# A change to a kernel

A Trainium2 kernel in raw Bass. Each change is traced through the code before it is run; then its result is given, and at the end why.

## The inputs

From the reference program:

~~~python
D_MODEL = 1024
BATCH = 1
SEQ = 512
DEPTH = 2
N_MIXERS = 2
N_META = 16
N_S5_LAYERS = (DEPTH + N_MIXERS - 1) // N_MIXERS
N_ATTN_LAYERS = DEPTH // N_MIXERS
S5_GROUP = 16
S5_GROUPS = D_MODEL // S5_GROUP
S5_STATE = 64
DT_MIN = 1e-3
DT_MAX = 1e-1
DA_HEADS = 8
DA_HEAD_DIM = D_MODEL // DA_HEADS // 2
DA_V_DIM = 2 * DA_HEAD_DIM
ROPE_THETA = 10000.0
Q_BLOCK = 128
D_FF = 256 * ((int(8 * D_MODEL / 3) + 255) // 256)
CONV_WIDTH = 3
EPS = 1e-6
kernel_name = "hybrid_s5_diffattn_convffn"
~~~

The reference program's inputs, by name, type and shape:

~~~text
x: float32 [1, 512, 1024]
meta_tokens: float32 [16, 1024]
norm_mix_gain: float32 [2, 1024]
norm_ffn_gain: float32 [2, 1024]
s5_a_re: float32 [1, 64, 64]
s5_a_im: float32 [1, 64, 64]
s5_log_dt: float32 [1, 64]
s5_b_re: float32 [1, 64, 64, 16]
s5_b_im: float32 [1, 64, 64, 16]
s5_c_re: float32 [1, 64, 16, 64]
s5_c_im: float32 [1, 64, 16, 64]
s5_d: float32 [1, 1024]
s5_w_glu: float32 [1, 1024, 2048]
s5_b_glu: float32 [1, 2048]
attn_w_qkv: float32 [1, 1024, 3072]
attn_lambda: float32 [1, 4, 64]
attn_subln_gain: float32 [1, 128]
attn_w_o: float32 [1, 1024, 1024]
ffn_w_up: float32 [2, 1024, 5632]
ffn_conv_w: float32 [2, 3, 5632]
ffn_conv_b: float32 [2, 5632]
ffn_w_down: float32 [2, 2816, 1024]
final_norm_gain: float32 [1024]
~~~

## The kernel

This version passes the check below. Parts that the changes do not touch are left out, as marked.

~~~python
import math
from contextlib import ExitStack
import numpy as np
import concourse.bass as bass
from concourse import mybir
F32 = mybir.dt.float32
F32R = mybir.dt.float32r
ACT = mybir.ActivationFunctionType
ALU = mybir.AluOpType
AX = mybir.AxisListType
P = 128
D = 1024
CT = D // P
META = 16
SEQ = 512
L = META + SEQ
FF = 2816
FT = FF // P
EPS = 1e-6
G, NST, GC = 64, 64, 16
T = 8
NK = L // T
BG = P // GC
HEADS, HD = 8, 64
LAMBDA_INIT = 0.8 - 0.6 * math.exp(-0.3 * 1)
CONV_W, CONV_B, GAIN_MIX, GAIN_FFN, B_GLU, SUBLN = 0, 264, 352, 368, 384, 400
PV_COLS = 401
U_GLU, U_UP0, U_DN0, U_QKV, U_WO, U_UP1, U_DN1, U_END = 0, 16, 60, 84, 108, 116, 160, 184
ALL = ((0, 264), (264, 264))
FROM12 = ((12, 258), (270, 258))
FROM16 = ((16, 256), (272, 256))
# ... lines 32 to 39 stand in the diff
TWO_PI = 2.0 * math.pi
# ... lines 41 to 44 left out
FREE = 1
# ... lines 46 to 54 left out
    half = HD // 2
    inv = (10000.0 ** (-np.arange(half, dtype=np.float32) / np.float32(half))).astype(np.float32)
# ... lines 57 to 62 left out
        self.eng, self.sem, self.base, self.k = eng, sem, 0, 0
# ... lines 64 to 67 left out
    def enter(self, i, steps):
        self.start, self.steps = self.base + self.k, steps
        self.base, self.k = i * steps + self.start, 0
    def leave(self, rounds):
        assert self.k == self.steps, (self.k, self.steps)
        self.base, self.k = self.start + rounds * self.steps, 0
def build(nc, inp, out):
    ds = bass.ds
    consts = nc.inline_tensor(shape_constants(), name="shape_constants").ap()
    ctx = ExitStack()
    with ctx:
        def sem(name):
            return ctx.enter_context(nc.semaphore(name))
        top = [0]
        def at(name, shape, dt, offset=None):
            words = int(np.prod(shape[1:]))
            o = top[0] if offset is None else offset
            if offset is None:
                top[0] += -(-words // 8) * 8
            return nc.alloc_sbuf_tensor_at(name, list(shape), dt, offset=WORDS0 + 4 * o)
        hT = at("hT", [P, CT, L], F32)
        O_HG = top[0]
        hgH = at("hgH", [P, CT, L], F32R)
        hgL = at("hgL", [P, CT, L], F32R)
        O_ACTH = top[0]
        actH = at("actH", [P, FT, L], F32R)
        O_ACTL = top[0]
        actL = at("actL", [P, FT, L], F32R)
        raw = at("raw", [P, 2, 8, P], F32)
        wH = at("wH", [P, 4, 8, P], F32R)
        O_WL = top[0]
        wL = at("wL", [P, 4, 8, P], F32R)
        O_WH = O_WL - 4096
        cst = at("cst", [P, 514], F32)
        PV = at("PV", [P, PV_COLS], F32)
        O_SCR = top[0]
        ones = at("ones", [P, P], F32)
        rstd = at("rstd", [P, L], F32)
        acc = at("acc", [P, L], F32)
        sqt = at("sqt", [P, L], F32)
        u = at("u", [P, 2, L + 2], F32)
        cg = at("cg", [P, L], F32)
        cv = at("cv", [P, L], F32)
        vstage = at("vstage", [P, 4, P], F32)
        tiny = at("tiny", [P, 640], F32)
# ... lines 113 to 130 stand in the diff
        AT = att("AT", [P, NT, P])
        Ob = att("Ob", [P, 2, NQ, P])
        On = att("On", [P, NQ, P])
        S0 = att("S0", [META, 2, HEADS, META])
        P0 = att("P0", [META, 2, HEADS, META])
        A0 = att("A0", [META, HEADS, META])
        AT0 = att("AT0", [META, HEADS, META])
# ... lines 138 to 150 stand in the diff
        END = (229344 - WORDS0) // 4
        assert top[0] <= END, (top[0], END)
        ident, swap64, swap32, mask = (cst[:, i * P:(i + 1) * P] for i in range(4))
        sgn, nsgn = cst[:, 512:513], cst[:, 513:514]
        ps = ctx.enter_context(nc.psum_tensor("ps", [P, 8, 512], F32))
        def pspan(slot, spans):
            return ps[:, 2 * slot:2 * slot + 2, 0:spans[0][1]]
# ... lines 158 to 166 stand in the diff
        w_lo = sem("w_lo")
        w_used = sem("w_used")
        glu_w = inp["s5_w_glu"]
        qkv_w, wo_w = inp["attn_w_qkv"], inp["attn_w_o"]
        up_w, down_w = inp["ffn_w_up"], inp["ffn_w_down"]
        def cols(mat, c0, r0=0, nk=8):
            return mat[r0:r0 + nk * P, ds(c0, P)].rearrange("(k p) c -> p k c", p=P)
        def load_unit(sp, n, src, slot, nk=8):
            if not isinstance(n, int) or n >= 2:
                sp.wait_ge(w_lo, n - 1)
            sp.dma_start(raw[:, slot % 2, 0:nk, :], src).then_inc(raw_in[slot % 2], 16)
        def split_hi(act, n, slot, half, nk=8):
            act.wait_ge(raw_in[slot % 2], half * 16 + 16)
            if not isinstance(n, int) or n >= 4:
                act.wait_ge(w_used, n - 3)
            nc.scalar.activation(wH[:, slot, 0:nk], raw[:, slot % 2, 0:nk], ACT.Copy).then_inc(w_hi, 1)
        def split_lo(pool, n, slot, nk=8):
# ... lines 184 to 186 left out
        def unit_products(pe, n, slot, bank, xH, xL, spans, kt0, nk, first, last, ready=None):
# ... lines 188 to 233 left out
        WBT = s5("WBT", [P, BG, P])
# ... lines 235 to 247 left out
        R = s5("R", [P, BG, NK])
# ... lines 249 to 260 left out
        eps_col = tiny[:, 0:1]
# ... lines 262 to 264 left out
        mx, nm, esum = tiny[:, 8:10], tiny[:, 10:12], tiny[:, 12:14]
        ratio = tiny[:, 14:15]
        inv = tiny[:, 16:24].rearrange("p (i c) -> p i c", c=2)
        hsq, hrt, hinv = (tiny[:, 32:36], tiny[:, 24:28]), tiny[:, 40:44], tiny[:, 48:52]
        by_c = lambda t: t.rearrange("p (c h) -> p c h", c=2)
        mx0, sum0, inv0 = by_c(f0[:, 0:16]), by_c(f0[:, 16:32]), by_c(f0[:, 32:48])
        ratio0, sq0, rt0, rinv0 = (f0[:, k:k + 8] for k in (48, 56, 64, 72))
        sub_gain = tiny[:, 56:57]
# ... lines 273 to 309 left out
        zt_ps = sem("zt_ps")
# ... lines 311 to 317 stand in the diff
        hg_hi = [sem(f"hg_hi{i}") for i in range(3)]
        hg_lo = [sem(f"hg_lo{i}") for i in range(3)]
        sq_sum = [sem(f"sq_sum{i}") for i in range(3)]
        stat_ps = [sem(f"stat_ps{i}") for i in range(3)]
        stat_sqrt = [sem(f"stat_sqrt{i}") for i in range(3)]
# ... lines 323 to 342 left out
        cs_in = sem("cs_in")
# ... lines 344 to 347 left out
        rope_sw = sem("rope_sw")
        qk_set = sem("qk_set")
        v_norm = sem("v_norm")
        v_turned = sem("v_turned")
        v_set = sem("v_set")
        mask_set = sem("mask_set")
        head_in = sem("head_in")
        first = sem("first")
        sc_ps = sem("sc_ps")
        max_set = sem("max_set")
        probs_set = sem("probs_set")
        diff_set = sem("diff_set")
        pt_ps = sem("pt_ps")
        at_set = sem("at_set")
        o_ps = sem("o_ps")
        o_set = sem("o_set")
        o_sq = sem("o_sq")
        sub_root = sem("sub_root")
        on_set = sem("on_set")
        ot_ps = sem("ot_ps")
        o_hi = sem("o_hi")
        o_lo = sem("o_lo")
# ... lines 370 to 406 left out
        def _(sp):
# ... lines 408 to 429 left out
            def load_next(b, par):
                sp.wait_ge(xt_ps, b - 1)
                sp.wait_ge(xn_set, b - 1)
# ... lines 433 to 442 left out
            for n in range(2, 16):
# ... lines 444 to 452 stand in the diff
            ffn_loads(sp, 1)
            for t in range(SEQ // P):
                sp.wait_ge(y_out, t + 1)
                sp.dma_start(out[0][t * P:(t + 1) * P, :], ytok[:, t]).then_inc(out_done, 16)
            sp.wait_ge(out_done, 16 * (SEQ // P))
        @block.tensor
        def _(pe):
# ... lines 460 to 582 left out
            def stat_products(i):
                pe.wait_ge(sq_sum[i], CT)
                for b in range(2):
                    mm = nc.tensor.matmul(ps[:, STAT[i] + b, 0:264], ones[:, :], acc[:, 264 * b:264 * b + 264],
                                          start=True, stop=True)
                mm.then_inc(stat_ps[i], 1)
            def hg_ready(i):
                def ready(kt):
                    pe.wait_ge(hg_hi[i], kt + 1)
                    pe.wait_ge(hg_lo[i], kt + 1)
                return ready
# ... lines 594 to 636 left out
            def y_transposes(ct, n, m):
                pe.wait_ge(h_new[3], n + FREE)
# ... lines 639 to 641 left out
                for t in range(SEQ // P):
# ... lines 643 to 729 stand in the diff
                pe.wait_ge(first, 4)
                for h in range(HEADS):
                    mm = nc.tensor.transpose(ps[0:META, 5, h * META:(h + 1) * META], A0[:, h],
                                             ident[0:META, 0:META])
                mm.then_inc(first, 1)
            def first_output():
                pe.wait_ge(first, 6)
                for h in range(HEADS):
                    mm = nc.tensor.matmul(ps[0:META, 6 + h // 4, (h % 4) * P:(h % 4 + 1) * P], AT0[:, h],
                                          vtok[0:META, 0, h * P:(h + 1) * P], start=True, stop=True)
                mm.then_inc(first, 1)
            def first_back():
                pe.wait_ge(first, 10)
# ... lines 743 to 766 stand in the diff
                        pe.wait_ge(first, 13)
                    if kt == HEADS - 1:
                        turn_head(HEADS - 1)
# ... lines 770 to 783 stand in the diff
        def _(act):
            for s in (v_set, y_sqs):
# ... lines 786 to 789 left out
            act.dma_start(gd[:, 0:T], inp["norm_mix_gain"][0].rearrange("(g c) -> g c", c=GC).unsqueeze(1)
                          .broadcast_to([G, T, GC])).then_inc(s_an, 16)
            act.dma_start(gd[:, T], inp["s5_d"][0].rearrange("(g c) -> g c", c=GC)).then_inc(s_an, 16)
            act.dma_start(sm[:, 0], inp["s5_log_dt"].broadcast_to([P, G])).then_inc(s_dt, 16)
# ... lines 794 to 930 left out
            def ffn(l, spans, t0):
# ... lines 932 to 949 left out
                else:
# ... lines 951 to 957 left out
                    act.wait_ge(y_set, CT + 1 + FREE)
                    nc.scalar.activation(yrt, ytot, ACT.Sqrt, bias=eps_col, scale=1.0 / D).then_inc(y_root, 1)
            def out_squares(n):
                act.wait_ge(y_set, n + 1 + FREE)
                for t in range(SEQ // P):
                    if n + t:
                        act.wait_ge(y_sqs, 4 * n + t + FREE)
# ... lines 965 to 1037 stand in the diff
                    for m in range(4):
                        split_hi(act, i * 4 + (U_WO + 4 + m), m, i * 2 + (U_WO // 2 + 2 + m // 2))
                        round_hg(2, i * 4 + m, i * 4 + (GAIN_FFN + 8 + m), (2, i * 4 + (m + 1)))
            glu()
# ... lines 1042 to 1049 stand in the diff
        def _(dve):
# ... lines 1051 to 1252 left out
            def ffn(l, spans, spans_down, t0):
# ... lines 1254 to 1294 left out
                else:
# ... lines 1296 to 1311 left out
                    dve.wait_ge(y_sqs, 4 * CT + FREE)
                    V.tensor_reduce(ytot, ysum.rearrange("p (n t) -> p t n", t=4), AX.X, ALU.add).then_inc(y_set, 1)
                    dve.wait_ge(y_root, 1)
                    link(V.reciprocal(yinv, yrt))
                    dve.wait_ge(y_set, CT + 1 + FREE)
                    for t in range(SEQ // P):
                        V.tensor_scalar(ytok[:, t], ytok[:, t], yinv[:, t:t + 1], None, ALU.mult).then_inc(y_out, 1)
            def y_turned(n, m):
                if m == 0:
                    dve.wait_ge(fgain_in, 16)
                dve.wait_ge(yt_ps, n + 1 + FREE)
# ... lines 1323 to 1400 stand in the diff
                dve.wait_ge(first, 1)
                s0 = ps[0:META, 4:6, 0:HEADS * META].rearrange("p c (h k) -> p c h k", k=META)
                link(V.tensor_reduce(mx0, s0, AX.X, ALU.max))
                V.tensor_tensor(S0[:, :], s0, over(mx0, META), ALU.subtract).then_inc(first, 1)
            def first_difference():
# ... lines 1406 to 1411 left out
                V.tensor_tensor(A0[:, :], A0[:, :], P0[:, 0], ALU.add).then_inc(first, 1)
            def first_copied():
                dve.wait_ge(first, 5)
                V.tensor_copy(AT0[:, :], ps[0:META, 5, 0:HEADS * META]
                              .rearrange("p (h q) -> p h q", q=META)).then_inc(first, 1)
            def first_squares():
# ... lines 1418 to 1421 left out
                V.tensor_reduce(sq0, ON0[:, :], AX.X, ALU.add).then_inc(first, 1)
            def first_norm():
                dve.wait_ge(first, 9)
                link(V.reciprocal(rinv0, rt0))
                V.tensor_tensor(ON0[:, :], O0[:, :], over(rinv0, P), ALU.mult).then_inc(first, 1)
            def first_rest():
# ... lines 1428 to 1461 stand in the diff
                    for m in range(4):
                        n = i * 4 + m
# ... lines 1464 to 1470 stand in the diff
                h = span(hT[:, ds(ct, 1)].rearrange("p a t -> p (a t)"), spans)
                V.tensor_tensor(h, h, pspan(2 + m % 2, spans), ALU.add).then_inc(h_new[1 + 2 * l], 1)
            glu()
            ffn(0, ALL, ALL, 0)
            dve.wait_ge(lam_in, 16)
            t = tiny[:, 384:512].rearrange("p (a b) -> p a b", a=2)
# ... lines 1477 to 1484 stand in the diff
        def _(pool):
# ... lines 1486 to 1585 left out
            def qkv():
                clear_sum(1)
                with pool.Fori(0, 6) as i:
                    for c in range(4):
                        split_lo(pool, i * 4 + (U_QKV + 4 + c), c)
# ... lines 1591 to 1616 left out
~~~

## The check

Each version is built for the chip and then run in the instruction-level simulator with its race detector on. The run must end, and the outputs must be finite and agree with the reference within bounds. A version can fail by a data race, a semaphore race, a deadlock, NaN or inf, wrong values, a read of memory that it has not written, or a refusal by the build. The simulator fills memory that was never written with NaN and refuses most reads of bytes that still belong to an earlier tile.

## Change 1, to the kernel above

~~~diff
--- before.py
+++ after.py
@@ -32,8 +32,7 @@
 TILES = ((0, META),) + tuple((META + P * i, P) for i in range(SEQ // P))
 NT = len(TILES)
 NQ = NT - 1
-CUT = META + 2 * P
-PS_COL = 512 - CUT
+NS = HEADS * NQ
 SCALE = HD ** -0.5
 WORDS0 = 16512
 MAGIC = 1.5 * 2.0 ** 23
@@ -113,18 +112,19 @@
         O_SPARE = top[0]
         cs = at("cs", [P, 2, L], F32, offset=O_SPARE)
         fgain = at("fgain", [P, D], F32, offset=O_SPARE)
-        qk = at("qk", [P, 2 * HEADS, L], F32, offset=O_ACTH)
-        vtok = at("vtok", [P, NT, D], F32, offset=O_ACTH + 2 * HEADS * L)
-        O_OT = O_ACTH + 2 * HEADS * L + NT * D
+        qk = at("qk", [P, 4, L], F32, offset=O_ACTH)
+        qk0 = at("qk0", [P, 2 * HEADS, META], F32, offset=O_ACTH + 4 * L)
+        O_VTOK = O_ACTH + 4 * L + 2 * HEADS * META
+        vtok = at("vtok", [P, NT, D], F32, offset=O_VTOK)
+        O_OT = O_VTOK + NT * D
         oH = at("oH", [P, CT, L], F32R, offset=O_OT)
         oL = at("oL", [P, CT, L], F32R, offset=O_OT + CT * L)
-        assert O_OT + 2 * CT * L <= O_ACTL + FT * L
-        o_att = [O_HG]
+        o_att = [O_OT + 2 * CT * L]
         def att(name, shape, dt=F32):
             t = at(name, shape, dt, offset=o_att[0])
             words = int(np.prod(shape[1:])) * mybir.dt.size(dt) // 4
             o_att[0] += -(-words // 8) * 8
-            assert o_att[0] <= O_ACTH or O_OT < o_att[0] <= O_ACTL + FT * L
+            assert o_att[0] <= O_ACTL + FT * L
             return t
         Pb = att("Pb", [P, 2, L])
         Ab = att("Ab", [P, L])
@@ -138,13 +138,8 @@
         O0 = att("O0", [META, HEADS, P])
         ON0 = att("ON0", [META, HEADS, P])
         f0 = att("f0", [META, 128])
-        o_hg = o_att[0]
-        o_att[0] = O_OT + 2 * CT * L
-        qs = att("qs", [P, L])
-        ks = att("ks", [P, L])
         identB = att("identB", [P, P], mybir.dt.bfloat16)
         maskB = att("maskB", [P, P], mybir.dt.bfloat16)
-        o_att[0] = o_hg
         osq = att("osq", [P, P])
         ytok = at("ytok", [P, SEQ // P, D], F32, offset=O_HG)
         ysq = at("ysq", [P, P], F32, offset=O_HG + 4 * D)
@@ -158,9 +153,25 @@
         def span(ap, spans):
             t0, w = spans[0]
             return ap[:, t0:t0 + 2 * w].rearrange("p (a b) -> p a b", a=2)
-        def score_row(c, nq, nk):
-            return ps[0:nq, 2 * c:2 * c + 2].rearrange("p a b -> p (a b)")[:, PS_COL:PS_COL + nk]
-        turned_row = ps[:, 7:8, :]
+        ps_row = ps[:, :, :].rearrange("p b t -> p (b t)")
+        def score_base(i):
+            return (112, 640) if i == NQ - 1 else (0, 512)
+        def score_row(i, c):
+            b = score_base(i)[c]
+            return ps_row[:, b:b + sum(TILES[i + 1])]
+        def score_rows(i):
+            b0, b1 = score_base(i)
+            return ps_row[:, b0:2 * b1 - b0].rearrange("p (c k) -> p c k", c=2)[:, :, 0:sum(TILES[i + 1])]
+        def probs_at(i):
+            return ps[:, 3, 0:(i + 1) * P], (ps[0:META, 3, 256:384], ps[0:META, 3, 256:384],
+                                             ps[0:META, 3, 384:512], ps[0:META, 2, 128:256])[i]
+        def out_at(i):
+            return ps[:, 3, 384:512] if i < 2 else ps[:, 2, 0:P]
+        def turned(h):
+            return ps[:, 2 if h < HEADS - 2 else h - (HEADS - 2)]
+        vt = u[:, 0, 2:2 + L]
+        def unit_bank(n):
+            return 4 + 2 * (n % 2)
         first_row = ps[:, 7, 0:HEADS * META].rearrange("p (h q) -> p h q", q=META)
         raw_in = [sem(f"raw_in{i}") for i in range(2)]
         w_hi = sem("w_hi")
@@ -311,7 +322,7 @@
         z_hi = sem("z_hi")
         z_lo = sem("z_lo")
         t1_set = sem("t1_set")
-        STAT = (2, 6, 2)
+        STAT = (2, 0, 2)
         glu_sig = sem("glu_sig")
         glu_free = sem("glu_free")
         h_new = [sem(f"h_new{i}") for i in range(4)]
@@ -444,9 +455,8 @@
                 load_unit(sp, n, cols(glu_w[0], (n % 2) * D + (n // 2) * P), n)
             ffn_loads(sp, 0)
             sp.dma_start(cs[:, :].rearrange("p a t -> p (a t)"), consts[:, 514:514 + 2 * L]).then_inc(cs_in, 16)
-            with sp.Fori(0, 6) as i:
-                for c in range(4):
-                    load_unit(sp, i * 4 + (U_QKV + c), cols(qkv_w[0], i * (4 * P) + c * P), c)
+            for n in range(3 * HEADS):
+                load_unit(sp, U_QKV + n, cols(qkv_w[0], (n % 3) * D + (n // 3) * P), n % 4)
             with sp.Fori(0, 2) as i:
                 for c in range(4):
                     load_unit(sp, i * 4 + (U_WO + c), cols(wo_w[0], i * (4 * P) + c * P), c)
@@ -643,87 +653,72 @@
                     mm = nc.tensor.transpose(ps[:, m % 2, t * P:(t + 1) * P],
                                              (cg, cv)[m % 2][:, t * P:(t + 1) * P], ident)
                 mm.then_inc(yt_ps, 1)
-            def qkv():
-                def tile(n, m, ready=None):
-                    unit_products(pe, n + U_QKV, m, 2 * m, hgH, hgL, ALL, 0, 8, True, True, ready)
-                tile(0, 0, hg_ready(1))
-                stat_products(1)
-                tile(1, 1)
-                tile(2, 2)
-                pe.wait_ge(stat_sqrt[1], 1)
-                tile(3, 3)
-                with pe.Fori(0, 3) as i:
-                    for m in range(4):
-                        pe.wait_ge(qk_set, i * 4 + (2 + m + FREE))
-                        tile(i * 4 + (4 + m), m)
-                def v_transposes(n, m):
-                    pe.wait_ge(v_norm, n + FREE)
-                    if m == 0:
-                        pe.wait_ge(qk_set, 2 * HEADS + 1 + FREE)
-                    pe.wait_ge(v_set, (n - 2 if m else n - 1) + FREE)
-                    for t, (t0, tn) in enumerate(TILES):
-                        o = (ps[0:tn, 5 + 2 * (m % 2), 0:P] if t == 0 else
-                             ps[:, 4 + 2 * (m % 2), (t - 1) * P:t * P])
-                        mm = nc.tensor.transpose(o, (cg, cv)[m % 2][:, t0:t0 + tn], ident)
-                    mm.then_inc(v_turned, 1)
-                pe.wait_ge(qk_set, 2 * HEADS - 1 + FREE)
-                with pe.Fori(0, 2) as i:
-                    for m in range(4):
-                        n = i * 4 + m
-                        pe.wait_ge(v_norm, (n - 1 if m else i * 3) + FREE)
-                        unit_products(pe, n + (U_QKV + 2 * HEADS), m, 2 * (m % 2), hgH, hgL, ALL, 0, 8, True, True)
-                        if m:
-                            v_transposes(n, m - 1)
-                    v_transposes(i * 4 + 4, 3)
-            def scores(h, i, n):
+            def unit_part(n, k0, k1):
+                head, j = n // 3, n % 3
+                if k0 == 0:
+                    pe.wait_ge(w_hi, U_QKV + n + 1)
+                    pe.wait_ge(w_lo, U_QKV + n + 1)
+                    if n < 2:
+                        pe.wait_ge(h_new[1], CT - 1 + n + FREE)
+                    elif j == 0:
+                        pe.wait_ge(qk_set, 2 * head + 1 + FREE)
+                    elif j == 1:
+                        pe.wait_ge(v_set, head + FREE)
+                    else:
+                        pe.wait_ge(qk_set, 2 * head + 2 + FREE)
+                for k in range(k0, k1):
+                    if n == 0:
+                        pe.wait_ge(hg_hi[1], k + 1)
+                        pe.wait_ge(hg_lo[1], k + 1)
+                    for w, x, s0, s1 in ((wH, hgH, True, False), (wH, hgL, False, False), (wL, hgH, False, True)):
+                        for b, (t0, tw) in enumerate(ALL):
+                            mm = nc.tensor.matmul(ps[:, unit_bank(n) + b, 0:tw], w[:, n % 4, k, :], x[:, k, t0:t0 + tw],
+                                                  start=k == 0 and s0, stop=k == 7 and s1)
+                if k1 == 8:
+                    mm.then_inc(w_used, 1)
+            def v_transposes(h):
+                pe.wait_ge(v_norm, h + 1 + FREE)
+                bank = unit_bank(3 * h + 2)
+                for t, (t0, tn) in enumerate(TILES):
+                    o = ps[0:tn, bank + 1, 0:P] if t == 0 else ps[:, bank, (t - 1) * P:t * P]
+                    mm = nc.tensor.transpose(o, vt[:, t0:t0 + tn], ident)
+                mm.then_inc(v_turned, 1)
+            def scores(n):
+                h, i = n // NQ, n % NQ
                 q0, nq = TILES[i + 1]
                 nk = q0 + nq
+                if n:
+                    pe.wait_ge(probs_set, n)
+                if i == 0:
+                    pe.wait_ge(qk_set, 2 * h + 3 + FREE)
+                if i == NQ - 1 and h >= 2:
+                    pe.wait_ge(o_lo, h - 1 + FREE)
+                q, k = qk[:, h % 2], qk[:, 2 + h % 2]
                 for c in range(2):
-                    if not isinstance(n, int) or n:
-                        pe.wait_ge(probs_set, n * 2 + (c - 1))
-                    if c == 0 and i == 0:
-                        pe.wait_ge(head_in, h + 1)
+                    base = score_base(i)[c]
                     half = slice(HD * c, HD * c + HD)
-                    pieces = [(0, PS_COL, 0, min(nk, CUT))] + ([(1, -CUT, CUT, nk)] if nk > CUT else [])
-                    for bank, col, a, b in pieces:
-                        nc.tensor.matmul(ps[:, 2 * c + bank, a + col:b + col], qs[half, q0:nk], ks[half, a:b],
+                    pieces = [(0, (400, 384)[c]), ((400, 384)[c], nk)] if i == NQ - 1 else [(0, nk)]
+                    for a, b in pieces:
+                        nc.tensor.matmul(ps_row[:, base + a:base + b], q[half, q0:nk], k[half, a:b],
                                          start=True, stop=b < nk)
-                    nc.tensor.matmul(ps[:, 2 * c + bank, q0 + col:nk + col], identB[:, :], maskB[:, :],
-                                     start=False, stop=True).then_inc(sc_ps, 1)
-            def attend(h, n, i, par, first_head=False, last=False):
-                pe.wait_ge(diff_set, n + 1)
-                for t in (*range(1, i + 2), 0):
-                    k0, kn = TILES[t]
-                    o = ps[0:kn, 6, 0:P] if t == 0 else ps[:, 4, (t - 1) * P:t * P]
-                    mm = nc.tensor.transpose(o, Ab[:, k0:k0 + kn], ident)
-                mm.then_inc(pt_ps, 1)
-                if not (last and i >= NQ - 2):
-                    scores(h + 1 if i >= NQ - 2 else h, (i + 2) % NQ, n + 2)
-                if i == 3 and not first_head:
-                    turn_head(h - 1)
-                pe.wait_ge(o_set, n)
-                pe.wait_ge(at_set, n + 1)
-                for t in (*range(1, i + 2), 0):
-                    kn = TILES[t][1]
-                    mm = nc.tensor.matmul(ps[:, 5, P:2 * P], AT[0:kn, t, :], vtok[0:kn, t, ds(h * P, P)],
-                                          start=t == 1, stop=t == 0)
-                mm.then_inc(o_ps, 1)
+                    mm = nc.tensor.matmul(ps_row[:, base + q0:base + nk], identB[:, :], maskB[:, :],
+                                          start=False, stop=True)
+                mm.then_inc(sc_ps, 1)
             def turn_head(h):
-                pe.wait_ge(first, 13)
                 pe.wait_ge(on_set, h + 1)
                 pe.wait_ge(o_lo, h + FREE)
+                if h >= HEADS - 2:
+                    pe.wait_ge(probs_set, NS)
                 for t in range(NQ):
-                    mm = nc.tensor.transpose(ps[:, 7, t * P:(t + 1) * P], On[:, t], ident)
+                    mm = nc.tensor.transpose(turned(h)[:, t * P:(t + 1) * P], On[:, t], ident)
                 mm.then_inc(ot_ps, 1)
             def first_scores():
-                pe.wait_ge(mask_set, 1)
                 pe.wait_ge(qk_set, 2 * HEADS + 1 + FREE)
-                pe.wait_ge(v_set, HEADS - 1 + FREE)
                 for h in range(HEADS):
                     for c in range(2):
                         half = slice(HD * c, HD * c + HD)
                         o = ps[0:META, 4 + c, h * META:(h + 1) * META]
-                        nc.tensor.matmul(o, qk[half, h, 0:META], qk[half, HEADS + h, 0:META], start=True, stop=False)
+                        nc.tensor.matmul(o, qk0[half, h], qk0[half, HEADS + h], start=True, stop=False)
                         mm = nc.tensor.matmul(o, identB[:, 0:META], maskB[:, 0:META], start=False, stop=True)
                 mm.then_inc(first, 1)
             def first_turned():
@@ -743,24 +738,73 @@
                 for h in range(HEADS):
                     mm = nc.tensor.transpose(ps[:, 7, h * META:(h + 1) * META], ON0[:, h], ident[0:META, 0:META])
                 mm.then_inc(first, 1)
-            def attention():
-                first_scores()
-                pe.wait_ge(v_norm, HEADS + FREE)
-                scores(0, 0, 0)
-                scores(0, 1, 1)
-                first_turned()
-                pe.wait_ge(v_set, HEADS + FREE)
-                first_output()
-                pe.wait_ge(first, 8)
-                for i in range(NQ):
-                    attend(0, i, i, 0, first_head=True)
-                    if i == 2:
-                        first_back()
-                with pe.Fori(0, HEADS // 2 - 1) as h:
-                    for i in range(2 * NQ):
-                        attend(h * 2 + (1 + i // NQ), h * (2 * NQ) + (NQ + i), i % NQ, 1 - i // NQ)
-                for i in range(NQ):
-                    attend(HEADS - 1, (HEADS - 1) * NQ + i, i, 1, last=True)
+            def attend(h, i):
+                n = h * NQ + i
+                q_next, k_next, v_next = 3 * (h + 2), 3 * (h + 1) + 1, 3 * (h + 1) + 2
+                more, more_q = h + 1 < HEADS, h + 2 < HEADS
+                if n:
+                    pe.wait_ge(o_set, n)
+                pe.wait_ge(diff_set, n + 1)
+                for t in (*range(1, i + 2), 0):
+                    k0, kn = TILES[t]
+                    o = probs_at(i)[1] if t == 0 else probs_at(i)[0][:, (t - 1) * P:t * P]
+                    mm = nc.tensor.transpose(o, Ab[:, k0:k0 + kn], ident)
+                mm.then_inc(pt_ps, 1)
+                if n + 2 < NS:
+                    scores(n + 2)
+                if i == 0 and h >= 2:
+                    turn_head(h - 2)
+                if n == NS - 2:
+                    turn_head(HEADS - 2)
+                if i == 0 and more:
+                    unit_part(k_next, 0, 4)
+                elif i == 1 and more:
+                    unit_part(v_next, 0, 3)
+                elif i == 2 and more:
+                    unit_part(v_next, 5, 7)
+                elif i == 3 and more_q:
+                    unit_part(q_next, 1, 5)
+                if n == NS - NQ:
+                    first_turned()
+                if n == NS - NQ + 2:
+                    first_back()
+                if i == 0:
+                    pe.wait_ge(v_set, h + 1 + FREE)
+                pe.wait_ge(at_set, n + 1)
+                for t in (*range(1, i + 2), 0):
+                    kn = TILES[t][1]
+                    mm = nc.tensor.matmul(out_at(i), AT[0:kn, t, :], vtok[0:kn, t, h * P:(h + 1) * P],
+                                          start=t == 1, stop=t == 0)
+                mm.then_inc(o_ps, 1)
+                if i == 0 and more:
+                    unit_part(k_next, 4, 8)
+                elif i == 1 and more:
+                    unit_part(v_next, 3, 5)
+                elif i == 2 and more:
+                    unit_part(v_next, 7, 8)
+                    if more_q:
+                        unit_part(q_next, 0, 1)
+                elif i == 3 and more:
+                    v_transposes(h + 1)
+                    if more_q:
+                        unit_part(q_next, 5, 8)
+                if n == NS - NQ - 2:
+                    first_scores()
+                if n == NS - NQ:
+                    first_output()
+            def qkv_attention():
+                unit_part(0, 0, 8)
+                stat_products(1)
+                unit_part(1, 0, 8)
+                unit_part(2, 0, 8)
+                pe.wait_ge(mask_set, 1)
+                scores(0)
+                unit_part(3, 0, 4)
+                v_transposes(0)
+                scores(1)
+                unit_part(3, 4, 8)
+                for n in range(NS):
+                    attend(n // NQ, n % NQ)
             def out_projection():
                 def ready(kt):
                     if kt == 0:
@@ -770,14 +814,14 @@
                     pe.wait_ge(o_hi, kt + 1)
                     pe.wait_ge(o_lo, kt + 1 + FREE)
                 for n in range(CT):
-                    if n >= 2:
-                        pe.wait_ge(h_new[2], n - 1 + FREE)
-                    unit_products(pe, U_WO + n, n % 4, 2 * (n % 2), oH, oL, ALL, 0, 8, True, True,
+                    if n >= 4:
+                        pe.wait_ge(h_new[2], n - 3 + FREE)
+                    unit_products(pe, U_WO + n, n % 4, 2 * ((n + 2) % 4), oH, oL, ALL, 0, 8, True, True,
                                   ready if n == 0 else None)
+                pe.wait_ge(h_new[2], CT - 2 + FREE)
             glu()
             ffn(0, ALL, ALL)
-            qkv()
-            attention()
+            qkv_attention()
             out_projection()
             ffn(1, FROM12, FROM16)
         @block.scalar
@@ -965,73 +1009,87 @@
                     ins = nc.scalar.activation(ysq[:, :], ps[:, n % 2, t * P:(t + 1) * P], ACT.Square,
                                                accum_out=ysum[:, 4 * n + t:4 * n + t + 1])
                     ins.then_inc(y_sqs, 1)
-            def qkv():
+            def rope_swap(n):
+                r = 2 * (n // 3) + n % 3
+                act.wait_ge(w_used, U_QKV + n + 1)
+                act.wait_ge(qk_set, r + 1 + FREE)
+                for q in range(4):
+                    p = 32 * (q ^ 1)
+                    ins = nc.scalar.activation(span(cg[32 * q:32 * q + 32], ALL),
+                                               ps[p:p + 32, unit_bank(n):unit_bank(n) + 2, 0:264], ACT.Copy)
+                ins.then_inc(rope_sw, 1)
+            def split_next(n):
+                split_hi(act, U_QKV + n + 4, n % 4, (U_QKV + n + 4) // 2)
+            def v_out(h):
+                act.wait_ge(v_turned, h + 1 + FREE)
+                b = unit_bank(3 * h + 2)
+                o = slice(h * P, (h + 1) * P)
+                nc.scalar.activation(vtok[:, 1:NT, o], ps[:, b].rearrange("p (t c) -> p t c", c=P), ACT.Copy)
+                nc.scalar.activation(vtok[0:META, 0:1, o], ps[0:META, b + 1:b + 2, 0:P], ACT.Copy).then_inc(v_set, 1)
+            def exponentials(n):
+                i = n % NQ
+                act.wait_ge(max_set, n + 1)
+                nk = sum(TILES[i + 1])
+                for c in range(2):
+                    ins = nc.scalar.activation(Pb[:, c, 0:nk], score_row(i, c), ACT.Exp, bias=nm[:, c:c + 1],
+                                               scale=SCALE, accum_out=esum[:, c:c + 1])
+                ins.then_inc(probs_set, 1)
+            def attend(h, i):
+                n = h * NQ + i
+                more = h + 1 < HEADS
+                if i < 2 and more:
+                    rope_swap(3 * (h + 1) + i)
+                    split_next(3 * (h + 1) + i)
+                if n + 2 < NS:
+                    exponentials(n + 2)
+                if i == 0 and h:
+                    head_root(h - 1)
+                if i == 0 and h >= 2:
+                    head_out(h - 2)
+                if n == NS - 2:
+                    head_out(HEADS - 2)
+                if n == NS - NQ - 1:
+                    act.wait_ge(first, 2)
+                    nc.scalar.activation(P0[:, :], S0[:, :], ACT.Exp, scale=SCALE).then_inc(first, 1)
+                if n == NS - NQ + 1:
+                    act.wait_ge(first, 8)
+                    nc.scalar.activation(rt0, sq0, ACT.Sqrt, bias=eps_col[0:META], scale=1.0 / P).then_inc(first, 1)
+                if n == NS - NQ + 2:
+                    act.wait_ge(first, 11)
+                    nc.scalar.activation(oH[:, :, 0:META], first_row, ACT.Copy, scale=sub_gain).then_inc(first, 1)
+                act.wait_ge(o_set, n + 1)
+                if n:
+                    act.wait_ge(o_sq, n)
+                nc.scalar.activation(osq[:, :], Ob[:, h % 2, i], ACT.Square,
+                                     accum_out=hsq[h % 2][:, i:i + 1]).then_inc(o_sq, 1)
+                if i == 2 and more:
+                    split_next(3 * (h + 1) + 2)
+                if i == 3 and more:
+                    v_out(h + 1)
+            def head_root(h):
+                act.wait_ge(o_sq, (h + 1) * NQ)
+                nc.scalar.activation(hrt, hsq[h % 2], ACT.Sqrt, bias=eps_col, scale=1.0 / P).then_inc(sub_root, 1)
+            def head_out(h):
+                act.wait_ge(ot_ps, h + 1 + FREE)
+                nc.scalar.activation(oH[:, h, META:L], turned(h), ACT.Copy, scale=sub_gain).then_inc(o_hi, 1)
+            def qkv_attention():
                 root(1)
                 act.wait_ge(w_used, U_QKV)
                 nc.scalar.activation(identB[:, :], ident, ACT.Copy)
                 nc.scalar.activation(maskB[:, :], mask, ACT.Copy).then_inc(mask_set, 1)
-                with act.Fori(0, 4) as i:
-                    for m in range(4):
-                        split_hi(act, i * 4 + (U_QKV + 4 + m), m, i * 2 + (U_QKV // 2 + 2 + m // 2))
-                        act.wait_ge(w_used, i * 4 + (U_QKV + 1 + m))
-                        act.wait_ge(qk_set, i * 4 + (m + 1) + FREE)
-                        for q in range(4):
-                            r = q ^ 1
-                            ins = nc.scalar.activation(span(cg[32 * q:32 * q + 32], ALL),
-                                                       ps[32 * r:32 * r + 32, 2 * m:2 * m + 2, 0:264], ACT.Copy)
-                        ins.then_inc(rope_sw, 1)
-                with act.Fori(0, 2) as i:
-                    for m in range(4):
-                        split_hi(act, i * 4 + (U_QKV + 20 + m), m, i * 2 + (U_QKV // 2 + 10 + m // 2))
-                        act.wait_ge(v_turned, i * 4 + (m + 1) + FREE)
-                        b = 4 + 2 * (m % 2)
-                        o = ds((i * 4 + m) * P, P)
-                        nc.scalar.activation(vtok[:, 1:NT, o], ps[:, b].rearrange("p (t c) -> p t c", c=P), ACT.Copy)
-                        nc.scalar.activation(vtok[0:META, 0:1, o], ps[0:META, b + 1:b + 2, 0:P],
-                                             ACT.Copy).then_inc(v_set, 1)
-            def exponentials(n, i):
-                nk = sum(TILES[i + 1])
-                for c in range(2):
-                    act.wait_ge(max_set, n * 2 + (c + 1))
-                    nc.scalar.activation(Pb[:, c, 0:nk], score_row(c, P, nk), ACT.Exp, bias=nm[:, c:c + 1],
-                                         scale=SCALE, accum_out=esum[:, c:c + 1]).then_inc(probs_set, 1)
-            def attend(h, n, i, par, first_head=False, last=False):
-                if not (last and i >= NQ - 2):
-                    exponentials(n + 2, (i + 2) % NQ)
-                if i == 1 and not first_head:
-                    head_root(h - 1, 1 - par)
-                if i == 3 and not first_head:
-                    head_out(h - 1)
-                act.wait_ge(o_set, n + 1)
-                act.wait_ge(o_sq, n)
-                nc.scalar.activation(osq[:, :], Ob[:, par, i], ACT.Square,
-                                     accum_out=hsq[par][:, i:i + 1]).then_inc(o_sq, 1)
-            def head_root(h, par):
-                act.wait_ge(o_sq, (h + 1) * NQ)
-                nc.scalar.activation(hrt, hsq[par], ACT.Sqrt, bias=eps_col, scale=1.0 / P).then_inc(sub_root, 1)
-            def head_out(h):
-                act.wait_ge(ot_ps, h + 1 + FREE)
-                nc.scalar.activation(oH[:, ds(h, 1), META:L], turned_row, ACT.Copy, scale=sub_gain).then_inc(o_hi, 1)
-            def attention():
+                rope_swap(0)
+                split_next(0)
+                rope_swap(1)
+                split_next(1)
+                split_next(2)
+                exponentials(0)
+                v_out(0)
+                exponentials(1)
+                for n in range(NS):
+                    attend(n // NQ, n % NQ)
+                act.wait_ge(qk_set, 2 * HEADS + 1 + FREE)
                 act.dma_start(fgain[:, :], inp["final_norm_gain"].unsqueeze(0).broadcast_to([P, D])).then_inc(fgain_in, 16)
-                act.wait_ge(w_used, U_WO)
-                act.wait_ge(first, 2)
-                nc.scalar.activation(P0[:, :], S0[:, :], ACT.Exp, scale=SCALE).then_inc(first, 1)
-                exponentials(0, 0)
-                exponentials(1, 1)
-                act.wait_ge(first, 8)
-                nc.scalar.activation(rt0, sq0, ACT.Sqrt, bias=eps_col[0:META], scale=1.0 / P).then_inc(first, 1)
-                for i in range(NQ):
-                    attend(0, i, i, 0, first_head=True)
-                    if i == 2:
-                        act.wait_ge(first, 11)
-                        nc.scalar.activation(oH[:, :, 0:META], first_row, ACT.Copy, scale=sub_gain).then_inc(first, 1)
-                with act.Fori(0, HEADS // 2 - 1) as h:
-                    for i in range(2 * NQ):
-                        attend(h * 2 + (1 + i // NQ), h * (2 * NQ) + (NQ + i), i % NQ, 1 - i // NQ)
-                for i in range(NQ):
-                    attend(HEADS - 1, (HEADS - 1) * NQ + i, i, 1, last=True)
-                head_root(HEADS - 1, 1)
+                head_root(HEADS - 1)
                 head_out(HEADS - 1)
             def out_projection():
                 with act.Fori(0, 2) as i:
@@ -1042,8 +1100,7 @@
             ffn(0, ALL, 0)
             act.wait_ge(lam_sum, 1)
             nc.scalar.activation(lam_e, lam_s, ACT.Exp).then_inc(lam_exp, 1)
-            qkv()
-            attention()
+            qkv_attention()
             out_projection()
             ffn(1, FROM12, META)
         @block.vector
@@ -1323,78 +1380,82 @@
                 V.tensor_tensor(ytok[:, :, ds(n * P, P)], ps[:, m % 2].rearrange("p (t c) -> p t c", c=P),
                                 fgain[:, ds(n * P, P)].unsqueeze(1).broadcast_to([P, SEQ // P, P]),
                                 ALU.mult).then_inc(y_set, 1)
-            def qkv():
-                dve.wait_ge(stat_sqrt[1], 1)
-                dve.wait_ge(cs_in, 16)
-                link(V.reciprocal(rstd[:, :], sqt[:, :]))
-                V.tensor_tensor(cs[:, :], cs[:, :], rstd[:, :].unsqueeze(1).broadcast_to([P, 2, L]),
-                                ALU.mult).then_inc(qk_set, 1)
-                dve.wait_ge(qk_set, 1 + FREE)
-                with dve.Fori(0, 4) as i:
-                    link.enter(i, 4)
-                    for m in range(4):
-                        dve.wait_ge(rope_sw, i * 4 + (m + 1))
-                        V.tensor_tensor(span(cv, ALL), pspan(m, ALL), span(cs[:, 0], ALL), ALU.mult)
-                        link(V.tensor_tensor(cg[:, :], cg[:, :], cs[:, 1], ALU.mult))
-                        V.tensor_tensor(qk[:, ds(i * 4 + m, 1)], cv[:, :].unsqueeze(1), cg[:, :].unsqueeze(1),
-                                        ALU.add).then_inc(qk_set, 1)
-                link.leave(4)
-                dve.wait_ge(qk_set, 2 * HEADS + 1 + FREE)
-                with dve.Fori(0, 2) as i:
-                    for m in range(4):
-                        dve.wait_ge(w_used, i * 4 + (U_QKV + 17 + m))
-                        dve.wait_ge(v_turned, (i * 4 + (m - 1) if m >= 2 else i * 4) + FREE)
-                        V.tensor_tensor(span((cg, cv)[m % 2], ALL), pspan(m % 2, ALL), span(rstd, ALL),
-                                        ALU.mult).then_inc(v_norm, 1)
-            def maxima(n, i, next_head=None):
+            def rope(n):
+                h, j = n // 3, n % 3
+                dve.wait_ge(rope_sw, 2 * h + j + 1)
+                V.tensor_tensor(span(cv, ALL), pspan(unit_bank(n) // 2, ALL), span(cs[:, 0], ALL), ALU.mult)
+                link(V.tensor_tensor(cg[:, :], cg[:, :], cs[:, 1], ALU.mult))
+                V.tensor_tensor(qk[:, 2 * j + h % 2], cv[:, :], cg[:, :], ALU.add)
+                V.tensor_tensor(qk0[:, j * HEADS + h], cv[:, 0:META], cg[:, 0:META], ALU.add).then_inc(qk_set, 1)
+            def norm_v(h):
+                dve.wait_ge(w_used, U_QKV + 3 * h + 3)
+                dve.wait_ge(v_turned, h + FREE)
+                V.tensor_tensor(span(vt, ALL), pspan(unit_bank(3 * h + 2) // 2, ALL), span(rstd, ALL),
+                                ALU.mult).then_inc(v_norm, 1)
+            def maxima(n):
+                dve.wait_ge(sc_ps, n + 1)
+                link(V.tensor_reduce(mx, score_rows(n % NQ), AX.X, ALU.max))
+                V.tensor_scalar(nm, mx, -SCALE, None, ALU.mult).then_inc(max_set, 1)
+            def difference(n):
+                i = n % NQ
                 nk = sum(TILES[i + 1])
-                for c in range(2):
-                    dve.wait_ge(sc_ps, n * 2 + (c + 1))
-                    link(V.tensor_reduce(mx[:, c:c + 1], score_row(c, P, nk), AX.X, ALU.max))
-                    V.tensor_scalar(nm[:, c:c + 1], mx[:, c:c + 1], -SCALE, None, ALU.mult).then_inc(max_set, 1)
-                if next_head is not None:
-                    take_head(next_head)
-            def take_head(h):
-                V.tensor_copy(qs[:, :].unsqueeze(1), qk[:, ds(h, 1)])
-                V.tensor_copy(ks[:, :].unsqueeze(1), qk[:, ds(h + HEADS, 1)]).then_inc(head_in, 1)
-            def difference(n, i):
-                nk = sum(TILES[i + 1])
-                dve.wait_ge(probs_set, n * 2 + 2)
-                if not isinstance(n, int) or n:
+                dve.wait_ge(probs_set, n + 1)
+                if n:
                     dve.wait_ge(pt_ps, n)
                 link(V.reciprocal(inv[:, i], esum))
                 link(V.tensor_scalar(ratio, esum[:, 0:1], inv[:, i, 1:2], nlam, ALU.mult, ALU.mult))
                 V.scalar_tensor_tensor(Ab[:, 0:nk], Pb[:, 1, 0:nk], ratio, Pb[:, 0, 0:nk],
                                        ALU.mult, ALU.add).then_inc(diff_set, 1)
                 dve.wait_ge(diff_set, n + 1)
-            def attend(h, n, i, par, first_head=False, last=False):
+            def attend(h, i):
+                n = h * NQ + i
                 dve.wait_ge(pt_ps, n + 1)
-                dve.wait_ge(o_ps, n)
-                V.tensor_copy(AT[:, 1:i + 2], ps[:, 4].rearrange("p (t q) -> p t q", q=P)[:, 0:i + 1])
-                V.tensor_copy(AT[0:META, 0], ps[0:META, 6, 0:P]).then_inc(at_set, 1)
-                if not (last and i == NQ - 1):
-                    difference(n + 1, (i + 1) % NQ)
-                if not (last and i >= NQ - 2):
-                    maxima(n + 2, (i + 2) % NQ, h + 1 if i == 1 and not last else None)
-                if i == 2 and not first_head:
-                    head_norm(h - 1, 1 - par)
+                if n:
+                    dve.wait_ge(o_ps, n)
+                V.tensor_copy(AT[:, 1:i + 2], probs_at(i)[0].rearrange("p (t q) -> p t q", q=P))
+                V.tensor_copy(AT[0:META, 0], probs_at(i)[1]).then_inc(at_set, 1)
+                if n + 1 < NS:
+                    difference(n + 1)
+                if i < 2 and h + 1 < HEADS:
+                    rope(3 * (h + 1) + i)
+                if i == 3 and h + 1 < HEADS:
+                    norm_v(h + 1)
+                if n == NS - NQ - 1:
+                    first_centred()
+                if n == NS - NQ + 1:
+                    first_squares()
+                if n + 2 < NS:
+                    maxima(n + 2)
+                if i == 1 and h:
+                    head_norm(h - 1)
+                if i == 0 and h >= 2:
+                    head_rest(h - 2)
+                if n == NS - 2:
+                    head_rest(HEADS - 2)
                 dve.wait_ge(o_ps, n + 1)
-                dve.wait_ge(o_sq, n)
-                V.tensor_scalar(Ob[:, par, i], ps[:, 5, P:2 * P], inv[:, i, 0:1], None, ALU.mult).then_inc(o_set, 1)
-                if i == 3 and not first_head:
-                    head_rest(h - 1)
-            def head_norm(h, par):
+                if n:
+                    dve.wait_ge(o_sq, n)
+                V.tensor_scalar(Ob[:, h % 2, i], out_at(i), inv[:, i, 0:1], None, ALU.mult).then_inc(o_set, 1)
+                if n == NS - NQ - 1:
+                    first_difference()
+                if n == NS - NQ:
+                    first_copied()
+                if n == NS - NQ + 1:
+                    first_norm()
+                if n == NS - NQ + 2:
+                    first_rest()
+            def head_norm(h):
                 dve.wait_ge(sub_root, h + 1)
                 dve.wait_ge(o_set, (h + 1) * NQ)
                 dve.wait_ge(ot_ps, h + FREE)
                 link(V.reciprocal(hinv, hrt))
-                V.tensor_tensor(On[:, :], Ob[:, par], hinv.unsqueeze(2).broadcast_to([P, NQ, P]),
+                V.tensor_tensor(On[:, :], Ob[:, h % 2], hinv.unsqueeze(2).broadcast_to([P, NQ, P]),
                                 ALU.mult).then_inc(on_set, 1)
                 dve.wait_ge(on_set, h + 1)
             def head_rest(h):
                 dve.wait_ge(o_hi, h + 1)
-                V.scalar_tensor_tensor(oL[:, ds(h, 1), META:L], turned_row, sub_gain,
-                                       oH[:, ds(h, 1), META:L].bitcast(F32), ALU.mult, ALU.subtract).then_inc(o_lo, 1)
+                V.scalar_tensor_tensor(oL[:, h, META:L], turned(h), sub_gain, oH[:, h, META:L].bitcast(F32),
+                                       ALU.mult, ALU.subtract).then_inc(o_lo, 1)
             def over(t, n):
                 return t.unsqueeze(len(t.shape)).broadcast_to([*t.shape, n])
             def first_centred():
@@ -1428,34 +1489,26 @@
                 dve.wait_ge(first, 12)
                 V.scalar_tensor_tensor(oL[:, :, 0:META], first_row, sub_gain, oH[:, :, 0:META].bitcast(F32),
                                        ALU.mult, ALU.subtract).then_inc(first, 1)
-            def attention():
+            def qkv_attention():
+                dve.wait_ge(stat_sqrt[1], 1)
+                dve.wait_ge(cs_in, 16)
+                link(V.reciprocal(rstd[:, :], sqt[:, :]))
+                V.tensor_tensor(cs[:, :], cs[:, :], rstd[:, :].unsqueeze(1).broadcast_to([P, 2, L]),
+                                ALU.mult).then_inc(qk_set, 1)
+                dve.wait_ge(qk_set, 1 + FREE)
                 dve.wait_ge(lam_exp, 1)
                 link(V.tensor_tensor(nlam, lam_e[:, 1:2], lam_e[:, 0:1], ALU.subtract))
                 link(V.tensor_scalar(nlam, nlam, LAMBDA_INIT, None, ALU.subtract))
                 link(V.tensor_scalar(sub_gain, PV[:, SUBLN:SUBLN + 1], 1.0 - LAMBDA_INIT, None, ALU.mult))
-                take_head(0)
-                dve.wait_ge(w_used, U_WO)
-                first_centred()
-                maxima(0, 0)
-                first_difference()
-                difference(0, 0)
-                maxima(1, 1)
-                first_copied()
-                first_squares()
-                for i in range(NQ):
-                    attend(0, i, i, 0, first_head=True)
-                    if i == 0:
-                        first_norm()
-                    if i == 3:
-                        first_rest()
-                with dve.Fori(0, HEADS // 2 - 1) as h:
-                    link.enter(h, 2 * (4 * NQ + 1))
-                    for i in range(2 * NQ):
-                        attend(h * 2 + (1 + i // NQ), h * (2 * NQ) + (NQ + i), i % NQ, 1 - i // NQ)
-                link.leave(HEADS // 2 - 1)
-                for i in range(NQ):
-                    attend(HEADS - 1, (HEADS - 1) * NQ + i, i, 1, last=True)
-                head_norm(HEADS - 1, 1)
+                rope(0)
+                rope(1)
+                norm_v(0)
+                maxima(0)
+                difference(0)
+                maxima(1)
+                for n in range(NS):
+                    attend(n // NQ, n % NQ)
+                head_norm(HEADS - 1)
                 head_rest(HEADS - 1)
             def out_projection():
                 with dve.Fori(0, 2) as i:
@@ -1464,7 +1517,7 @@
                         dve.wait_ge(w_used, n + (U_WO + 1))
                         V.tensor_tensor(span(hT[:, ds(n, 1)].rearrange("p a t -> p (a t)"), ALL),
                                         span(hT[:, ds(n, 1)].rearrange("p a t -> p (a t)"), ALL),
-                                        pspan(m % 2, ALL), ALU.add).then_inc(h_new[2], 1)
+                                        pspan((m + 2) % 4, ALL), ALU.add).then_inc(h_new[2], 1)
                         split_gain(2, n, i * 4 + (GAIN_FFN + 8 + m), n + 1)
             def add_down(l, ct, used, m, spans):
                 dve.wait_ge(w_used, used)
@@ -1477,8 +1530,7 @@
             l4 = lam.rearrange("p (a c b) -> p a c b", a=2, c=2)
             link(V.tensor_tensor(t, l4[:, :, 0], l4[:, :, 1], ALU.mult))
             V.tensor_reduce(lam_s, t, AX.X, ALU.add).then_inc(lam_sum, 1)
-            qkv()
-            attention()
+            qkv_attention()
             out_projection()
             ffn(1, FROM12, FROM16, META)
         @block.gpsimd
~~~

### Trace

1. Inventory, in diff order.
 - Constants: `CUT`, `PS_COL` go, `NS = 32` comes.
 - SBUF: `qk` shrinks to 4 rows, `qk0` is new, `vtok`/`oH`/`oL` move down, the attention scratch leaves `O_HG`, `qs`/`ks` go.
 - PSUM: new `score_base`, `score_rows`, `probs_at`, `out_at`, `turned`, `unit_bank`; `vt` lies in `u`; `STAT[1]` goes 6 to 0.
 - SP: QKV weights load per head as q, k, v.
 - PE, ACT, DVE: projection and attention interleave in straight code; `sc_ps`, `max_set`, `probs_set` count once per tile; the `first` chain moves to heads 6 and 7.
 - Output projection: four bank pairs in place of two.

2. Space. `qk` 2112 + `qk0` 256 + `vtok` 5120 = 7488 words; `oH`, `oL` add 8448, giving 15936. The printed scratch is Pb 1056, Ab 528, AT 640, Ob 1024, On 512, S0 256, P0 256, A0 128, AT0 128, O0 1024, ON0 1024, f0 128, identB 64, maskB 64, osq 128 = 6960. The end is 22896 words = 91584 bytes, against `2*FT*L` = 23232 words = 92928 bytes. It fits by 1344 bytes.

3. Does the scratch overwrite live `actH`/`actL`? ACT writes `identB` after `w_used >= U_QKV`, so every FFN product has finished. DVE writes `qk` after `rope_sw`, itself after `w_used` 85. `hgH`/`hgL` stay live through unit 23, and no attention tile lies there now, so losing `w_used >= U_WO` costs nothing.

4. Score geometry. i=0..2: nk = 144, 272, 400 in banks 0 and 1. i=3: c0 covers 112..640, split at 400, so at column 512; c1 covers 640..1168, split at 384, so at 1024. The masks land at 512..640 and 1040..1168, each in one bank. In bank 1, c1's `start=True` clears bits after c0 has had its mask matmul, so nothing accumulates on lost bits. Do two row tiles meet in bank 1? c0 uses rows 0-63, c1 rows 64-127; the 128-row mask matmul lies between and conflicts with both row groups, and the Trainium skill's TensorE page has matmuls start and complete in program order. `score_rows(3)` takes 112..1168 as 2 x 528, which agrees.

5. Score reuse. `scores(n+2)` waits `probs_set >= n+2`, meaning exponentials n+1 ended, hence both readers. ACT's exp(n+2) overwrites `Pb` and `esum` after `max_set` n+3, and DVE issues `maxima(n+2)` after `difference(n+1)`, which ends on its own `diff_set` wait. `nm` is rewritten after `probs_set` n+2.

6. Bank 2, who shares it? Scores i=3, outputs i=2,3, meta probabilities i=3, turned heads 0..5. In attend(h,2), `scores(n+2)` has waited for exp of i=3 before `out_at(2)`; at n=30 `turn_head(6)` waits `probs_set` 32 instead. In attend(h,0), `turn_head(h-2)` follows `o_set >= n`. The next writer, scores of i=3, waits `o_lo >= h-1+FREE`, which `head_rest(h-2)` supplies. For h=0,1 no turned head exists. Closed.

7. Bank 3. Transposes follow `o_set >= n`; the AV product follows `at_set >= n+1`. Columns for i=2 are 0:384 and 384:512, output in bank 2; for i=1, 0:256, 256:384, 384:512. No overlap of live data.

8. Projection banks: units alternate 4-5 and 6-7. Units 0, 1 wait `h_new[1]` 7 and 8 plus FREE. Unit 2 waits `qk_set` 2+FREE: the scale gives 1, rope(0) 2. Unit 3 waits 3 (rope 1), unit 4 `v_set` 1, unit 5 `qk_set` 4 (rope 3), unit 6 `qk_set` 5 (rope 4). Each is the previous tenant's last reader. Unit 23 waits 16, rope(21), bank 6. Pieces: k 0-4-8, v 0-3-5-7-8, q 0-1-5-8, each complete and in unit order, so `w_used` keeps its meaning.

9. Weight splits. `split_next` runs n = 0,1,2, then 3..23: 24 splits, units 88..111, and output projection resumes at U_WO+4 = 112. Slot n%4 agrees as 84 divides by 4; raw count (84+n+4)//2 agrees by parity. The load column `(n % 3)*D + (n//3)*P` gives q, k, v of head n//3. The Pool lines shown still run 24 low splits.

10. Deadlock at start? PE: units 0,1,2, scores(0), half of unit 3, v_transposes(0), scores(1). ACT reaches exp(0) needing `max_set` 1; DVE does rope 0, rope 1, norm_v(0), maxima(0), all fed by PE before scores(1). scores(1) waits `probs_set` 1, available. Then v_out(0) has its transpose already. Middle, h=1: unit 7 needs split_next(3), after `w_used` 88, issued before the loop; unit 8 needs split 4, after unit 4 at the end of attend(0,0). No cycle.

11. `qk` double buffer: rope(3(h+1)) writes slot (h+1)%2, last read by scores of head h-1, whose `sc_ps` DVE has waited on. `qk0` gets all 16 rows; `first_scores` waits `qk_set` 17+FREE. `cg` is refilled by ACT only after `qk_set` r+1+FREE.

12. `vt` takes `u[:, 0, 2:530]`, leaving columns 0,1 alone; norm_v(h) waits `v_turned >= h+FREE` before overwriting. `vtok` is read after `v_set >= h+1+FREE`.

13. The `first` chain: 1 at PE 26, 2 DVE 27, 3 ACT 27, 4 DVE 27 end, 5 PE 28, 6 DVE 28 end, 7 PE 28 end, 8 DVE 29, 9 ACT 29, 10 DVE 29 end, 11 PE 30, 12 ACT 30, 13 DVE 30 end. ACT's exp(31) comes before its wait for 8, while `first_squares` precedes maxima(31): it needs only 7, so no circle. Banks 6-7 are free once v_set 8+FREE is met at attend(28). The inner lines of `first_squares` are left out.

14. Heads. head_norm(h-1) waits `ot_ps >= h-1+FREE`, from `turn_head(h-2)` in PE's attend(h,0). turn_head(6) at n=30 needs on_set 7, from DVE 29. Turned 6, 7 sit in banks 0, 1, read before unit 0's kt=6,7 pass their `o_lo` waits; unit 2 reuses them later.

15. Output projection: n+2 mod 4 gives 4,6,0,2,4,6,0,2; n>=4 waits n-3+FREE, the same bank's addition. Units 6, 7 end in banks 0-1 and 2-3, as before, and the final wait of 6+FREE restores what unit 7 formerly waited for. FFN entry thus sees the old state. `STAT[1]` in banks 0-1 is read before `qk_set` opens scores(0). `fgain` over `cs` waits for all ropes.

16. Weighing: no fault found. The riskiest access is bank 2, with turned heads against i=3 scores, closed by `pe.wait_ge(o_lo, h - 1 + FREE)`. Residual risk lies in the omitted Pool and FFN lines. The forecast is a pass.

Verdict before the run: it passes the check (chance of passing: 84 in 100).

### Result

The version failed with a data race.

~~~text
PsumBankConflict: PSUM bank conflict (core 0): PE WRITE(ps) and the earlier PE WRITE(ps) both use PSUM bank 1, partitions 0-31, and nothing orders them: the earlier instruction is PE instruction #4962 and engine PE is only synchronized with PE instructions through #4933. PSUM collision: two Tensor Engine matmuls from different row tiles (stationary operands at SBUF partitions 0 and 64, tiling mode 64x128) write the same PSUM bank quadrant (partitions 0-127 and 0-127) without ordering. The PE array runs different row tiles of one tiling mode concurrently; on trn2 this is NRT error 1004 (PSUM_COLLISION) at 4 or more fp32 columns per matmul and silently wrong sums at 1-2 columns.
Prior Instruction I-3012 :  PE Matmult out=[dt.float32@ps_set+512:[[4096, 128], [1, 128]]] in=[dt.float32@qk_70_set+1456:[[2112, 64], [1, 128]], dt.float32@qk_70_set+400:[[2112, 64], [1, 128]]] start_tensor_calc=True stop_tensor_calc=False tile_size=(64, 128) tile_position=(0, 0) 
Current Instruction I-3014 :  PE Matmult out=[dt.float32@ps_set+640:[[4096, 128], [1, 384]]] in=[dt.float32@qk_70_set+136224:[[2112, 64], [1, 384]], dt.float32@qk_70_set+135568:[[2112, 64], [1, 128]]] start_tensor_calc=True stop_tensor_calc=True tile_size=(64, 128) tile_position=(64, 0) 
~~~

## Trying a fix

Step 4 asked about this pair and settled it wrongly. Both matmuls are `scores(3)`: head 0, i=3. I-3012 is the second piece for c=0, writing 512:640 from row tile 0. I-3014 is the first piece for c=1, writing 640:1024 from row tile 64. Both are in bank 1, because `score_base` gives `(112, 640)`. The mask matmul between them is only queue order, which does not count here: PE is synchronized through #4933, and the earlier write is #4962. The packed i=3 layout set this off. Two 528-column rows without a shared bank would need banks 0 to 3, and bank 3 holds probabilities and outputs. A repair therefore has to supply a completion wait or an explicit drain between the two row tiles. `first_scores` uses separate banks, and i<2 and i=2 do too.

~~~diff
--- before.py
+++ after.py
@@ -363,5 +363,5 @@
         v_set = sem("v_set")
         mask_set = sem("mask_set")
-        head_in = sem("head_in")
+        sc_half = sem("sc_half")
         first = sem("first")
         sc_ps = sem("sc_ps")
@@ -704,4 +704,7 @@
                     mm = nc.tensor.matmul(ps_row[:, base + q0:base + nk], identB[:, :], maskB[:, :],
                                           start=False, stop=True)
+                    if i == NQ - 1 and c == 0:
+                        mm.then_inc(sc_half, 1)
+                        pe.wait_ge(sc_half, h + 1)
                 mm.then_inc(sc_ps, 1)
             def turn_head(h):
~~~

The c=0 mask matmul signals `sc_half` on completion, and PE waits for it before c=1 enters bank 1, so I-3012 is ordered before I-3014. The count is one per head, hence `h + 1`; PE alone raises and awaits it, so no cycle arises. It replaces the now unused `head_in`, so the semaphore total stays. Successive tiles are already ordered by `probs_set`. Later heads and the output projection have not yet been run and may hide another fault; a pass is likelier. Chance of passing: 82 in 100.

The patched version passed the check.

The run confirms that a completion wait between the two row tiles in bank 1 is enough for this check; the patched version was not run on a chip. The patch cures the fault: `sc_half` is raised by c=0's mask matmul, and the packed layout stays. The second piece of c=1, in bank 2, also waits, although it needs no order against c=0.

## Why change 1 failed

The Trainium skill's PSUM page has the rule: different row tiles may not write one bank at once, and software must synchronize them; disjoint columns do not help. Before the change, `2 * c:2 * c + 2` gave each row half its own two banks.

On a chip such a pair, when concurrent, was measured at error 1004 from 4 columns up. With the 128-row matmul in between it was not run, so harm is unclear.

The trace in hindsight. Step 4 went wrong. It asked the exact question, "Do two row tiles meet in bank 1?", and closed it with "the 128-row mask matmul lies between and conflicts with both row groups". It took that matmul, with the program order of starts and completions, to rule out overlap; the checker counts neither as an order. The TensorE page it leaned on shows matmuls of different row groups in flight together with ordered starts and ends.

Step 16 then named bank 2 as the riskiest access and left bank 1 out. The space total of 22896 words, the piece bounds and the `first` chain recount correctly.

To carry over. When a change packs PSUM outputs closer, list for each bank the start partition of every stationary operand, and require a completion wait or an explicit drain between matmuls of different row tiles of one tiling mode that write one bank and quadrant; neither disjoint columns, queue order nor a full-height matmul in between satisfied this checker.
